# Expert gate and up biases as one 96-row, three-part bf16 table, with the SBUF scratch layout rearranged around it

A Trainium2 kernel in raw Bass, reviewed for correctness before it was run.

## The reference

~~~python
import jax, jax.numpy as jnp
from jax import lax
import numpy as np
D_MODEL = 1024
BATCH = 1
SEQ = 256
DEPTH = 1
DEC_BATCH = 1
DEC_SEQ = 64
PAST_LEN = 128
CHUNK = 64
LEFT_CHUNKS = 8
ATT_WINDOW = LEFT_CHUNKS * CHUNK
BAND = ATT_WINDOW + CHUNK
N_HEADS = 16
HEAD_DIM = 64
D_ATT = N_HEADS * HEAD_DIM
MAX_REL = 128
N_REL = 2 * MAX_REL + 1
D_CONV = D_MODEL
CONV_WIDTH = 31
N_EXPERTS = 32
TOP_K = 4
D_EXPERT = D_MODEL
SWIGLU_LIMIT = 7.0
SWIGLU_ALPHA = 1.702
MOE_BLOCK = 128
LN_EPS = 1e-5
NEG_INF = -1e30
DN_ALPHA = (2 * DEPTH) ** 0.25
DN_BETA = (8 * DEPTH) ** -0.25
C_IN = 3 * D_ATT + 2 * D_CONV + 2 * D_MODEL
SPLITS = (D_ATT, 2 * D_ATT, 3 * D_ATT, 3 * D_ATT + D_CONV, 3 * D_ATT + 2 * D_CONV,
          3 * D_ATT + 2 * D_CONV + D_MODEL)
kernel_name = 'streaming_band_attn_conformer_conv_moe'
def layer_norm(x, g, b):
    xf = x.astype(jnp.float32)
    mu = xf.mean(-1, keepdims=True)
    var = jnp.square(xf - mu).mean(-1, keepdims=True)
    return ((xf - mu) * lax.rsqrt(var + LN_EPS)).astype(x.dtype) * g + b
def split_in_proj(x, w, b):
    h = x @ w + b
    q, k, v, ua, ub, ga, gb = jnp.split(h, SPLITS, axis=-1)
    hs = x.shape[:-1] + (N_HEADS, HEAD_DIM)
    u = ua * jax.nn.sigmoid(ub)
    return q.reshape(hs), k.reshape(hs), v.reshape(hs), u, ga, gb
def band_attention(q, k, v, q_pos, k_pos, rel_bias):
    s = jnp.einsum('bqhd,bkhd->bhqk', q, k).astype(jnp.float32) * (HEAD_DIM ** -0.5)
    rel = jnp.clip(q_pos[:, None] - k_pos[None, :], -MAX_REL, MAX_REL) + MAX_REL
    s = s + rel_bias[:, rel].astype(jnp.float32)[None]
    q_chunk = q_pos[:, None] // CHUNK
    k_chunk = k_pos[None, :] // CHUNK
    allowed = (k_pos[None, :] >= 0) & (k_chunk <= q_chunk) & (k_chunk >= q_chunk - LEFT_CHUNKS)
    s = jnp.where(allowed[None, None], s, NEG_INF)
    p = jax.nn.softmax(s, axis=-1).astype(v.dtype)
    return jnp.einsum('bhqk,bkhd->bqhd', p, v)
def conv_branch(u_ext, w_dw, b_dw, g, b, w_pw):
    y = lax.conv_general_dilated(u_ext, w_dw[:, None, :], window_strides=(1,), padding='VALID',
                                 dimension_numbers=('NWC', 'WIO', 'NWC'),
                                 feature_group_count=D_CONV) + b_dw
    y = layer_norm(y, g, b)
    return jax.nn.silu(y) @ w_pw
def moe(x, w_router, b_router, w_gate, b_gate, w_up, b_up, w_down, b_down):
    n, d = x.shape
    logits = (x @ w_router + b_router).astype(jnp.float32)
    top_val, top_idx = lax.top_k(logits, TOP_K)
    gate = jax.nn.softmax(top_val, axis=-1).astype(x.dtype)
    nk = n * TOP_K
    n_blocks = -(-nk // MOE_BLOCK) + N_EXPERTS
    flat_e = top_idx.reshape(-1)
    flat_tok = jnp.arange(nk, dtype=jnp.int32) // TOP_K
    order = jnp.argsort(flat_e, stable=True)
    sorted_e = flat_e[order]
    counts = jnp.zeros((N_EXPERTS,), jnp.int32).at[flat_e].add(1)
    start = jnp.cumsum(counts) - counts
    padded = (counts + MOE_BLOCK - 1) // MOE_BLOCK * MOE_BLOCK
    pad_end = jnp.cumsum(padded)
    pad_start = pad_end - padded
    dest = pad_start[sorted_e] + jnp.arange(nk, dtype=jnp.int32) - start[sorted_e]
    sorted_tok = flat_tok[order]
    row_tok = jnp.full((n_blocks * MOE_BLOCK,), n, jnp.int32).at[dest].set(sorted_tok)
    block_e = jnp.minimum(jnp.searchsorted(pad_end, jnp.arange(n_blocks, dtype=jnp.int32) * MOE_BLOCK,
                                           side='right'), N_EXPERTS - 1).astype(jnp.int32)
    x_pad = jnp.concatenate([x, jnp.zeros((1, d), x.dtype)], axis=0)
    xb = x_pad[row_tok].reshape(n_blocks, MOE_BLOCK, d)
    def expert_block(args):
        xe, e = args
        gt = jnp.minimum(xe @ w_gate[e] + b_gate[e], SWIGLU_LIMIT)
        up = jnp.clip(xe @ w_up[e] + b_up[e], -SWIGLU_LIMIT, SWIGLU_LIMIT)
        h = gt * jax.nn.sigmoid(SWIGLU_ALPHA * gt) * (up + 1.0)
        return h @ w_down[e] + b_down[e]
    yb = lax.map(expert_block, (xb, block_e)).reshape(n_blocks * MOE_BLOCK, d)
    y_assign = yb[dest] * gate.reshape(-1)[order][:, None]
    return jnp.zeros_like(x).at[sorted_tok].add(y_assign)
def setup_inputs(seed: int = 0) -> dict:
    key = jax.random.key(seed)
    ks = jax.random.split(key, 32)
    f32 = jnp.float32
    def nrm(k, shape, scale):
        return jax.random.normal(k, shape, f32) * scale
    att_cache = min(ATT_WINDOW, PAST_LEN)
    w_in = nrm(ks[5], (DEPTH, D_MODEL, C_IN), D_MODEL ** -0.5)
    w_in = w_in.at[:, :, 2 * D_ATT:3 * D_ATT].multiply(DN_BETA)
    return {
        'x_prompt': nrm(ks[0], (BATCH, SEQ, D_MODEL), 1.0),
        'x_sample': nrm(ks[1], (DEC_BATCH, DEC_SEQ, D_MODEL), 1.0),
        'cache_k': nrm(ks[2], (DEPTH, DEC_BATCH, att_cache, N_HEADS, HEAD_DIM), 1.0),
        'cache_v': nrm(ks[3], (DEPTH, DEC_BATCH, att_cache, N_HEADS, HEAD_DIM), 0.5),
        'state_conv': nrm(ks[4], (DEPTH, DEC_BATCH, CONV_WIDTH - 1, D_CONV), 0.5),
        'w_in': w_in,
        'b_in': nrm(ks[6], (DEPTH, C_IN), 0.02),
        'rel_bias': nrm(ks[7], (DEPTH, N_HEADS, N_REL), 0.1),
        'w_att_o': nrm(ks[8], (DEPTH, D_ATT, D_MODEL), D_ATT ** -0.5 * DN_BETA),
        'w_dw': nrm(ks[9], (DEPTH, CONV_WIDTH, D_CONV), CONV_WIDTH ** -0.5),
        'b_dw': nrm(ks[10], (DEPTH, D_CONV), 0.02),
        'conv_ln_g': 1.0 + nrm(ks[11], (DEPTH, D_CONV), 0.02),
        'conv_ln_b': nrm(ks[12], (DEPTH, D_CONV), 0.02),
        'w_pw': nrm(ks[13], (DEPTH, D_CONV, D_MODEL), D_CONV ** -0.5 * DN_BETA),
        'w_out': nrm(ks[14], (DEPTH, D_MODEL, D_MODEL), D_MODEL ** -0.5 * DN_BETA),
        'b_out': nrm(ks[15], (DEPTH, D_MODEL), 0.02),
        'ln1_g': 1.0 + nrm(ks[16], (DEPTH, D_MODEL), 0.02),
        'ln1_b': nrm(ks[17], (DEPTH, D_MODEL), 0.02),
        'w_router': nrm(ks[18], (DEPTH, D_MODEL, N_EXPERTS), D_MODEL ** -0.5),
        'b_router': nrm(ks[19], (DEPTH, N_EXPERTS), 0.01),
        'w_gate': nrm(ks[20], (DEPTH, N_EXPERTS, D_MODEL, D_EXPERT), D_MODEL ** -0.5 * DN_BETA),
        'b_gate': nrm(ks[21], (DEPTH, N_EXPERTS, D_EXPERT), 0.02),
        'w_up': nrm(ks[22], (DEPTH, N_EXPERTS, D_MODEL, D_EXPERT), D_MODEL ** -0.5 * DN_BETA),
        'b_up': nrm(ks[23], (DEPTH, N_EXPERTS, D_EXPERT), 0.02),
        'w_down': nrm(ks[24], (DEPTH, N_EXPERTS, D_EXPERT, D_MODEL), D_EXPERT ** -0.5 * DN_BETA),
        'b_down': nrm(ks[25], (DEPTH, N_EXPERTS, D_MODEL), 0.02),
        'ln2_g': 1.0 + nrm(ks[26], (DEPTH, D_MODEL), 0.02),
        'ln2_b': nrm(ks[27], (DEPTH, D_MODEL), 0.02),
    }
def reference(x_prompt, x_sample, cache_k, cache_v, state_conv, w_in, b_in, rel_bias, w_att_o,
              w_dw, b_dw, conv_ln_g, conv_ln_b, w_pw, w_out, b_out, ln1_g, ln1_b, w_router,
              b_router, w_gate, b_gate, w_up, b_up, w_down, b_down, ln2_g, ln2_b):
    B, S, _ = x_prompt.shape
    Bd, T, _ = x_sample.shape
    W = cache_k.shape[2]
    n_chunks = S // CHUNK
    keep_p = min(ATT_WINDOW, S)
    q_pos_s = PAST_LEN + jnp.arange(T, dtype=jnp.int32)
    k_pos_s = PAST_LEN - W + jnp.arange(W + T, dtype=jnp.int32)
    xp, xs = x_prompt, x_sample
    nkp, nvp, ncp, nks, nvs, ncs = [], [], [], [], [], []
    for l in range(DEPTH):
        rb = rel_bias[l]
        q, k, v, u, ga, gb = split_in_proj(xp, w_in[l], b_in[l])
        zpad = jnp.zeros((B, ATT_WINDOW, N_HEADS, HEAD_DIM), k.dtype)
        k_ext = jnp.concatenate([zpad, k], axis=1)
        v_ext = jnp.concatenate([zpad, v], axis=1)
        def chunk_attn(c):
            start = c * CHUNK
            qc = lax.dynamic_slice_in_dim(q, start, CHUNK, axis=1)
            kc = lax.dynamic_slice_in_dim(k_ext, start, BAND, axis=1)
            vc = lax.dynamic_slice_in_dim(v_ext, start, BAND, axis=1)
            q_pos = start + jnp.arange(CHUNK, dtype=jnp.int32)
            k_pos = start - ATT_WINDOW + jnp.arange(BAND, dtype=jnp.int32)
            return band_attention(qc, kc, vc, q_pos, k_pos, rb)
        o = lax.map(chunk_attn, jnp.arange(n_chunks, dtype=jnp.int32))
        y_att = jnp.moveaxis(o, 0, 1).reshape(B, S, D_ATT) @ w_att_o[l]
        u_ext = jnp.concatenate([jnp.zeros((B, CONV_WIDTH - 1, D_CONV), u.dtype), u], axis=1)
        y_conv = conv_branch(u_ext, w_dw[l], b_dw[l], conv_ln_g[l], conv_ln_b[l], w_pw[l])
        mix = jax.nn.sigmoid(ga) * y_att + jax.nn.sigmoid(gb) * y_conv
        xp = layer_norm(DN_ALPHA * xp + mix @ w_out[l] + b_out[l], ln1_g[l], ln1_b[l])
        ff = moe(xp.reshape(B * S, D_MODEL), w_router[l], b_router[l], w_gate[l], b_gate[l],
                 w_up[l], b_up[l], w_down[l], b_down[l]).reshape(B, S, D_MODEL)
        xp = layer_norm(DN_ALPHA * xp + ff, ln2_g[l], ln2_b[l])
        nkp.append(k[:, S - keep_p:])
        nvp.append(v[:, S - keep_p:])
        ncp.append(u_ext[:, S:])
        q, k, v, u, ga, gb = split_in_proj(xs, w_in[l], b_in[l])
        k_ext = jnp.concatenate([cache_k[l], k], axis=1)
        v_ext = jnp.concatenate([cache_v[l], v], axis=1)
        o = band_attention(q, k_ext, v_ext, q_pos_s, k_pos_s, rb)
        y_att = o.reshape(Bd, T, D_ATT) @ w_att_o[l]
        u_ext = jnp.concatenate([state_conv[l], u], axis=1)
        y_conv = conv_branch(u_ext, w_dw[l], b_dw[l], conv_ln_g[l], conv_ln_b[l], w_pw[l])
        mix = jax.nn.sigmoid(ga) * y_att + jax.nn.sigmoid(gb) * y_conv
        xs = layer_norm(DN_ALPHA * xs + mix @ w_out[l] + b_out[l], ln1_g[l], ln1_b[l])
        ff = moe(xs.reshape(Bd * T, D_MODEL), w_router[l], b_router[l], w_gate[l], b_gate[l],
                 w_up[l], b_up[l], w_down[l], b_down[l]).reshape(Bd, T, D_MODEL)
        xs = layer_norm(DN_ALPHA * xs + ff, ln2_g[l], ln2_b[l])
        nks.append(k_ext[:, T:])
        nvs.append(v_ext[:, T:])
        ncs.append(u_ext[:, T:])
    y_prompt = xp
    y_sample = xs
    new_k_prompt = jnp.stack(nkp, axis=0)
    new_v_prompt = jnp.stack(nvp, axis=0)
    new_conv_prompt = jnp.stack(ncp, axis=0)
    new_k_sample = jnp.stack(nks, axis=0)
    new_v_sample = jnp.stack(nvs, axis=0)
    new_conv_sample = jnp.stack(ncs, axis=0)
    return (y_prompt, y_sample, new_k_prompt, new_v_prompt, new_conv_prompt,
            new_k_sample, new_v_sample, new_conv_sample)
_drawn_inputs = setup_inputs
def setup_inputs(seed=0):
    import zlib
    import numpy as np
    out = dict(_drawn_inputs(seed))
    spreads = {}
    factors = {'rel_bias': 33.156,
     'w_att_o': 3.248,
     'b_dw': 8.0,
     'conv_ln_g': 26.74,
     'conv_ln_b': 26.521,
     'b_out': 9.145,
     'b_router': 6.077,
     'b_gate': 8.0,
     'b_up': 28.302,
     'b_down': 6.257,
     'ln2_g': 21.938,
     'ln2_b': 24.299}
    for name, (base, spread) in spreads.items():
        noise = np.random.default_rng([zlib.crc32(name.encode()), seed]).standard_normal(out[name].shape)
        drawn = base * np.exp(spread * noise) if base else spread * noise
        out[name] = __import__('jax').numpy.asarray(drawn.astype(out[name].dtype))
    for name, factor in factors.items():
        out[name] = (out[name] * factor).astype(out[name].dtype)
    return out
~~~

## The kernel before

This version passed the check below.

Parts that the change does not touch are left out, as marked.

~~~python
from contextlib import ExitStack
import concourse.bass as bass
from concourse import mybir
ALU = mybir.AluOpType
ACT = mybir.ActivationFunctionType
AXX = mybir.AxisListType.X
F32 = mybir.dt.float32
BF16 = mybir.dt.bfloat16
F16 = mybir.dt.float16
I32 = mybir.dt.int32
U32 = mybir.dt.uint32
P = 128
D = 1024
KC = D // P
NP_, NS_ = 256, 64
T = NP_ + NS_
TT = [(0, 128), (128, 128), (256, 64)]
H, HD = 16, 64
PAIRS = H // 2
PAST = 128
KW = 31
HALO = KW - 1
UEXT = 384
US = HALO + NP_ + HALO
CONVN = NP_ + HALO + NS_
E = 32
TOPK = 4
SLOTS = 32
Q = P // SLOTS
MAXB = T // SLOTS
MAXREL = 128
NREL = 2 * MAXREL + 1
REV = 384
ALPHA = 2.0 ** 0.25
EPS = 1e-5
LIMIT = 7.0
SW_ALPHA = 1.702
SCALE = HD ** -0.5
NEG = -1e30
def encoder_step(nc, x_prompt, x_sample, cache_k, cache_v, state_conv, w_in, b_in, rel_bias, w_att_o,
                 w_dw, b_dw, conv_ln_g, conv_ln_b, w_pw, w_out, b_out, ln1_g, ln1_b, w_router, b_router,
                 w_gate, b_gate, w_up, b_up, w_down, b_down, ln2_g, ln2_b,
                 y_prompt, y_sample, new_k_p, new_v_p, new_conv_p, new_k_s, new_v_s, new_conv_s):
    rev_dram = nc.dram_tensor("rev_bias", [H, REV], F32, kind="Internal").ap()
    def rows(ap):
        return ap[0].rearrange("(c p) n -> p c n", p=P)
    w_in_v = rows(w_in).rearrange("p c (b s n) -> p c b s n", s=2, n=512)
    w_pw_v, w_att_v, w_out_v = (rows(w).rearrange("p c (s n) -> p c s n", s=2) for w in (w_pw, w_att_o, w_out))
    wg_v, wu_v = (w[0].rearrange("e (p c) n -> e p c n", p=P) for w in (w_gate, w_up))
    wd_v = w_down[0].rearrange("e (q p j) n -> e p q (j n)", q=Q, j=2)
    ck_v = cache_k[0, 0].rearrange("t h d -> t (h d)")
    cv_v = cache_v[0, 0].rearrange("t h d -> t (h d)")
    nks_v = new_k_s[0, 0].rearrange("t h d -> t (h d)")
    nvs_v = new_v_s[0, 0].rearrange("t h d -> t (h d)")
    nkp_v = new_k_p[0, 0].rearrange("(t p) h d -> p t (h d)", p=P)
    nvp_v = new_v_p[0, 0].rearrange("(t p) h d -> p t (h d)", p=P)
    ctx = ExitStack()
    with ctx:
        WB = KC * D
        S0 = 6 * WB
        SB = ctx.enter_context(nc.sbuf_tensor("SB", [P, S0 + 7902], F32))
        PS = ctx.enter_context(nc.psum_tensor("PS", [P, 8, 512], F32))
        def view(off, *dims, rows=P):
            n = 1
            for d in dims:
                n *= d
            ap = SB[0:rows, off:off + n]
            if len(dims) == 2:
                ap = ap.rearrange("p (a b) -> p a b", a=dims[0])
            if len(dims) == 3:
                ap = ap.rearrange("p (a b c) -> p a b c", a=dims[0], b=dims[1])
            return ap
        def view16(off, dt, *dims, rows=P):
            n = 1
            for d in dims:
                n *= d
            ap = SB[0:rows, off:off + (n + 1) // 2].bitcast(dt)
            if len(dims) == 2:
                ap = ap.rearrange("p (a b) -> p a b", a=dims[0])
# ... lines 80 to 83 left out
        WG, WU, WD = (wbuf[2], wbuf[0]), (wbuf[1], wbuf[5]), (wbuf[4], wbuf[3])
# ... lines 85 to 101 left out
        xtok = view(3 * WB, 3, D)
        vtok = view(3 * WB + 3072, 3, D)
        cv_tok = view(3 * WB + 6144, D)
        ckT = view(3 * WB + 7168, KC, P)
        x1T = view(3 * WB + 3072, KC, T)
        ua = view(4 * WB, KC, T)
        zc = ua
        ga = view(4 * WB + 2560, KC, T)
        gb = view(4 * WB + 5120, KC, T)
        xT = view(5 * WB, KC, T)
        mixT = xT
        ub = view(5 * WB + 2560, KC, T)
        oT = ub
        uext = view(5 * WB + 5120, KC, UEXT)
        ktok = view(5 * WB + 5120, 3, D)
        par_rows = view(5 * WB + 2560, P, rows=80)
        dw_rows = view(5 * WB + 2560 + P, D, rows=KW)
        st_rows = view(5 * WB + 2560 + P + D, D, rows=HALO)
        raw_hm = view(S0 + 2560, 2, 512)
        raw_lo = view(S0 + 3584, 2, 256)
        bout_bc = view(S0, D)
        convout = view(S0, 2, D, rows=HALO)
        pT = [view(S0 + i * 1024, 1024) for i in range(2)]
        ln1g_bc, ln1b_bc = (view(S0 + 2560 + i * 1024, D) for i in range(2))
        xs = view(S0, 2560)
        yacc = view(S0 + 2560, 2560)
        M0 = S0 + 5120
        tin = view(M0, 256)
        xg = view(M0 + 256, 2, Q, SLOTS)
        hT = view(M0 + 512, 2, Q, SLOTS)
        ysb = view(M0 + 768, 256)
        scat = view(M0 + 1024, T)
        bias_hm = view16(M0 + 1344, BF16, 2, 2, 256)
        bias_lo = view16(M0 + 2522, BF16, 2, 256)
        ident = view(M0 + 1856, P)
        iota = view(M0 + 1984, E)
        gates = view(M0 + 2016, 3, E)
        rank = view(M0 + 2112, 3, E)
        rankT = view16(M0 + 2208, F16, T, rows=E)
        tbl = SB[E:E + 1, M0 + 2208:M0 + 2242].bitcast(I32)
        order = SB[E:E + 1, M0 + 2242:M0 + 2274].bitcast(I32)
        nblk = SB[E:E + 1, M0 + 2274:M0 + 2306].bitcast(I32)
        tbl3 = SB[E:E + 1, M0 + 2306:M0 + 2322].bitcast(I32)
        sel = view(M0 + 2368, 3, SLOTS)
        hot = view16(M0 + 2464, BF16, 2)
        hot16 = view16(M0 + 2465, F16, 2, rows=E)
        slotno = view(M0 + 2778, 1)
        slotcol = view(M0 + 2466, MAXB)
        slotbase = view(M0 + 2476, MAXB)
        eps_c = view(M0 + 2486, 1)
        gcol = view(M0 + 2487, 3)
        onehot = view(M0 + 2490, E)
        wr = view(M0 + 512, KC, E)
        br_bc = view(M0 + 256, E)
        sm = M0 + 1024
        stats = view(sm, 3, 12)
        mv = view(sm + 36, 3, 2)
        rstd = view(sm + 42, 3)
        shift = view(sm + 45, 3)
        nmax = view(sm + 48, 12)
        psumr = view(sm + 60, 12)
        rsum = view(sm + 72, 12)
        R0 = S0 + 2560
        lg = view(R0, 3, E)
        top8 = view(R0 + 96, 3, 8)
        idx8 = view(R0 + 120, 3, 8).bitcast(U32)
        idxf = view(R0 + 144, 3 * TOPK)
        e4 = view(R0 + 168, 3, 4)
        ssum = view(R0 + 180, 3)
        rs4 = view(R0 + 184, 3)
        ntop = view(R0 + 188, 3)
        term = view(R0 + 192, 3, TOPK, E)
        chosen = view16(R0 + 576, BF16, 3, E)
        cnt = view(R0 + 752, E, rows=1)
        nb = view(R0 + 784, E, rows=1)
        sel0 = view(R0 + 2208, 3, SLOTS)
        one_r = view(R0 + 816, E, rows=1)
        starts = view(R0 + 848, E + 2, rows=1)
        three = view(R0 + 1432, E // 2, rows=1)
        above_n = view(R0 + 882, E, MAXB, rows=1)
        tri = view16(R0 + 2048, BF16, P)
        ones16 = view16(R0 + 2112, BF16, P)
        R1 = R0 + 1200
        key = view(R1, E, rows=E)
# ... lines 186 to 192 left out
        def sem(name):
            if name not in sems:
                sems[name] = ctx.enter_context(nc.semaphore(name))
# ... lines 196 to 204 left out
        def weights(v, e):
            return v[bass.ds(e, 1)].rearrange("a p c n -> p (a c) n")
        def by_chunk(row):
            return row.rearrange("p (q c) -> p q c", c=KC)
        def x_part(tt, half):
            if tt < 2:
                return xs[:, D * tt + 512 * half:D * tt + 512 * half + 512]
            return xs[64 * half:64 * half + 64, 2 * D:2 * D + 512]
        block = ctx.enter_context(nc.Block())
        @block.sync
        def _(sp):
            for tt in range(2):
                sp.dma_start(xtok[:, tt, :], x_prompt[0, P * tt:P * tt + P, :]).then_inc(sem(f"x{tt}_in"), 16)
            sp.dma_start(xtok[0:NS_, 2, :], x_sample[0]).then_inc(sem("x2_in"), 16)
            for s in range(2):
                sp.dma_start(ring[s], w_in_v[:, :, 3, s, :]).then_inc(sem(f"ring{s}"), 16)
            sp.dma_start(ck_tok, ck_v).then_inc(sem("ck_in"), 16)
            sp.dma_start(cv_tok, cv_v).then_inc(sem("cv_in"), 16)
            sp.dma_start(bv_bc, b_in[:, 2 * D:3 * D].broadcast_to([P, D])).then_inc(sem("bv_in"), 16)
            sp.dma_start(bout_bc, b_out.broadcast_to([P, D])).then_inc(sem("bout_in"), 16)
            for k in range(Q):
                r, c = slice(32 * k, 32 * k + 32), slice(256 * k, 256 * k + 256)
                two = slice(512 * (k // 2), 512 * (k // 2) + 512)
                for which, b in enumerate((b_gate, b_up)):
                    sp.dma_start(raw_hm[r, which, :], b[0, :, two]).then_inc(sem("bias_in"), 16)
                    sp.dma_start(raw_lo[r, which, :], b[0, :, c]).then_inc(sem("bias_in"), 16)
                sp.dma_start(ysb[r, :], b_down[0, :, c]).then_inc(sem("bdown_in"), 16)
            def group(s, src, user, count):
                sp.wait_ge(sem(user), count)
                sp.dma_start(ring[s], src).then_inc(sem(f"ring{s}"), 16)
            with sp.Fori(1, 4) as i:
                for s in range(2):
                    group(s, w_in_v[:, :, bass.ds(i + 3, 1), s, :].rearrange("p c a n -> p c (a n)"), "proj_mm", i * 8 + (4 * s - 4))
            with sp.Fori(4, 6) as i:
                for s in range(2):
                    group(s, w_in_v[:, :, bass.ds(i - 4, 1), s, :].rearrange("p c a n -> p c (a n)"), "proj_mm", i * 8 + (4 * s - 4))
            for s in range(2):
                group(s, w_in_v[:, :, 2, s, :], "proj_mm", 44 + 4 * s)
            sp.dma_start(nks_v[0:PAST - NS_], ck_v[NS_:PAST]).then_inc(sem("kv_out"), 16)
            sp.dma_start(nvs_v[0:PAST - NS_], cv_v[NS_:PAST]).then_inc(sem("kv_out"), 16)
            sp.wait_ge(sem("convout_ready"), 4)
            sp.dma_start(new_conv_p[0, 0], convout[:, 0, :]).then_inc(sem("conv_out"), 16)
            sp.dma_start(new_conv_s[0, 0], convout[:, 1, :]).then_inc(sem("conv_out"), 16)
            def bias_rows(k):
                return bass.AP(tensor=rev_dram.tensor, offset=k * (H // 2) * REV, ap=[[1, P], [REV, H // 2], [1, 2 * P]])
            sp.wait_ge(sem("rev_out"), 16)
            sp.dma_start(relb[0], bias_rows(0)).then_inc(sem("relb0_in"), 16)
# ... lines 252 to 262 left out
            sp.wait_ge(sem("o_mm"), PAIRS)
            sp.wait_ge(sem("bias_ready"), 1)
            sp.dma_start(ln1g_bc, ln1_g.broadcast_to([P, D])).then_inc(sem("ln1_in"), 16)
            sp.dma_start(ln1b_bc, ln1_b.broadcast_to([P, D])).then_inc(sem("ln1_in"), 16)
            sp.dma_start(wr, w_router[0].rearrange("(p c) n -> p c n", p=P)).then_inc(sem("wr_in"), 16)
            sp.dma_start(br_bc, b_router.broadcast_to([P, E])).then_inc(sem("wr_in"), 16)
            for s in range(2):
                group(s, w_out_v[:, :, s, :], "ao_mm", 4 * (s + 1))
# ... lines 271 to 285 left out
            with sp.Fori(1, E // 2) as q:
                for par in range(2):
                    used = sp.value_load(tbl[0:1, bass.ds(q * 2 + (par - 1), 1)], min_val=1, max_val=200)
                    e = sp.value_load(order[0:1, bass.ds(q * 2 + par, 1)], min_val=0, max_val=E - 1)
                    load_halves(sp, WG[par], weights(wg_v, e), f"wg{par}", ["gate_half", "gate_done"], used)
                    load_halves(sp, WU[par], weights(wu_v, e), f"wu{par}", ["up_half", "up_done"], used)
                    load_halves(sp, WD[par], weights(wd_v, e), f"wd{par}", ["down_half", "down_done"], used)
            used = sp.value_load(tbl[0:1, E - 1:E], min_val=1, max_val=200)
            sp.wait_ge(sem("gate_done"), used)
            sp.dma_start(WG[0][:, 0, :], ln2_g.broadcast_to([P, D])).then_inc(sem("ln2_in"), 16)
            sp.dma_start(WG[0][:, 1, :], ln2_b.broadcast_to([P, D])).then_inc(sem("ln2_in"), 16)
            for tt in range(2):
                sp.wait_ge(sem("y_ready"), tt + 1)
# ... lines 299 to 305 left out
        def _(pool):
            n = [0]
            def link(ins):
                n[0] += 1
                ins.then_inc(sem("pool_chain"), 1)
                pool.wait_ge(sem("pool_chain"), n[0])
            pool.sem_inc(sem("proj_evac"), 4)
            pool.sem_inc(sem("yadd"), 3)
            for name in ("gsig", "h_ready", "y_sb", "hT_ready", "bc_mm", "gath_mm", "sel_ready"):
                pool.sem_inc(sem(name), 1)
            link(pool.memset(ident, 0.0))
            pool.affine_select(ident, ident, pattern=[[-1, P]], compare_op=ALU.not_equal, fill=1.0,
                               base=0, channel_multiplier=1).then_inc(sem("ident_ready"), 1)
            pool.memset(mean_w, 1.0 / D).then_inc(sem("consts"), 1)
            pool.memset(eps_c, EPS).then_inc(sem("consts"), 1)
            pool.memset(uext[:, :, 0:HALO], 0.0).then_inc(sem("uext_zero"), 1)
            pool.iota(iota, [[1, E]], base=0, channel_multiplier=0,
                      allow_small_or_imprecise_dtypes=True).then_inc(sem("iota_ready"), 1)
            pool.iota(slotbase, [[SLOTS, MAXB]], base=0, channel_multiplier=0,
                      allow_small_or_imprecise_dtypes=True).then_inc(sem("iota_ready"), 1)
            pool.wait_ge(sem("ident_ready"), 1)
            pool.wait_ge(sem("iota_ready"), 2)
            for g in range(Q):
                s = slice(32 * g, 32 * g + 32)
                pool.tensor_copy(onehot[s, :], ident[s, s]).then_inc(sem("onehot_ready"), 1)
                pool.wait_ge(sem("onehot_ready"), g + 1)
            pool.wait_ge(sem("xT_mm"), KC)
            pool.wait_ge(sem("bout_in"), 16)
            for tt, (_, r) in enumerate(TT):
                link(pool.tensor_scalar(xtok[0:r, tt, :], xtok[0:r, tt, :], ALPHA, None, ALU.mult))
                pool.tensor_tensor(xtok[0:r, tt, :], xtok[0:r, tt, :], bout_bc[0:r], ALU.add).then_inc(sem("xr_ready"), 1)
                pool.wait_ge(sem("xr_ready"), tt + 1)
            pool.wait_ge(sem("bias_in"), 256)
            hm = bias_hm.rearrange("p w h n -> p w (h n)")
            link(pool.tensor_copy(hm, raw_hm))
            link(pool.tensor_tensor(raw_hm, raw_hm, hm, ALU.subtract))
            for r in (slice(32, 64), slice(96, 128)):
                link(pool.tensor_copy(hm[r], raw_hm[r]))
            for part in range(2):
                link(pool.tensor_copy(bias_lo, raw_lo))
                link(pool.tensor_tensor(raw_lo, raw_lo, bias_lo, ALU.subtract))
            pool.tensor_copy(bias_lo, raw_lo).then_inc(sem("bias_ready"), 1)
            pool.wait_ge(sem("bias_ready"), 1)
            link(pool.memset(tri, 1.0))
            pool.affine_select(tri, tri, pattern=[[1, P]], compare_op=ALU.is_ge, fill=0.0,
                               base=0, channel_multiplier=-1).then_inc(sem("tri_ready"), 1)
            pool.memset(ones16, 1.0).then_inc(sem("tri_ready"), 1)
            pool.wait_ge(sem("tri_ready"), 2)
            pool.wait_ge(sem("rank_ready"), 1)
            link(pool.tensor_tensor(sel0, rank[:, :, 0:1].broadcast_to([P, 3, SLOTS]),
                                    iota.rearrange("p (a s) -> p a s", a=1).broadcast_to([P, 3, SLOTS]), ALU.subtract))
            pool.tensor_scalar(sel0, sel0, 0.0, None, ALU.is_equal).then_inc(sem("sel0_ready"), 1)
            pool.wait_ge(sem("tables_done"), 1)
            with pool.Fori(0, E) as k:
                first = pool.value_load(tbl[0:1, bass.ds(k, 1)], min_val=0, max_val=200)
                blocks = pool.value_load(nblk[0:1, bass.ds(k, 1)], min_val=1, max_val=MAXB)
                e = pool.value_load(order[0:1, bass.ds(k, 1)], min_val=0, max_val=E - 1)
                with pool.Fori(0, blocks) as b:
                    i = first + b
                    pool.wait_ge(sem("gath_mm"), i + 1)
                    pool.wait_ge(sem("sel_ready"), i + 1)
                    pool.wait_ge(sem("tables_done"), 1)
                    pool.tensor_tensor(sel, rank[:, :, bass.ds(e, 1)].broadcast_to([P, 3, SLOTS]),
                                       iota.rearrange("p (a s) -> p a s", a=1).broadcast_to([P, 3, SLOTS]),
                                       ALU.subtract).then_inc(sem("sel_diff"), 1)
                    pool.wait_ge(sem("sel_diff"), i + 1)
                    pool.wait_ge(sem("tables_done"), 1)
                    pool.tensor_tensor(sel, sel, slotbase[:, bass.ds(b, 1)].rearrange("p (a s) -> p a s", a=1).broadcast_to([P, 3, SLOTS]),
                                       ALU.subtract).then_inc(sem("sel_off"), 1)
                    pool.wait_ge(sem("tables_done"), 1)
                    pool.wait_ge(sem("sel_off"), i + 1)
                    pool.tensor_scalar(sel, sel, 0.0, None, ALU.is_equal).then_inc(sem("sel_ready"), 1)
                    pool.wait_ge(sem("bc_mm"), i + 1)
                    pool.wait_ge(sem("tables_done"), 1)
                    pool.tensor_copy(hot[:, 0:1], onehot[:, bass.ds(e, 1)]).then_inc(sem("hot_ready"), 1)
                    pool.tensor_copy(hot16[:, 0:1], onehot[0:E, bass.ds(e, 1)]).then_inc(sem("hot_ready"), 1)
            total = pool.value_load(tbl[0:1, E:E + 1], min_val=1, max_val=200)
            pool.wait_ge(sem("gath_mm"), total + 1)
            pool.wait_ge(sem("sel_ready"), total + 1)
            pool.tensor_tensor(sel, sel, sel, ALU.subtract).then_inc(sem("sel_ready"), 1)
        @block.scalar
        def _(act):
            act.dma_start(par_rows[0:56, :], b_in.rearrange("a (c p) -> (a c) p", p=P)).then_inc(sem("par_in"), 16)
            act.dma_start(par_rows[56:64, :], b_dw.rearrange("a (c p) -> (a c) p", p=P)).then_inc(sem("par_in"), 16)
            act.dma_start(par_rows[64:72, :], conv_ln_g.rearrange("a (c p) -> (a c) p", p=P)).then_inc(sem("par_in"), 16)
            act.dma_start(par_rows[72:80, :], conv_ln_b.rearrange("a (c p) -> (a c) p", p=P)).then_inc(sem("par_in"), 16)
            act.dma_start(rb_sb, rel_bias[0]).then_inc(sem("rb_in"), 16)
            for r in (slice(0, 16), slice(16, KW)):
                act.dma_start(dw_rows[r], w_dw[0, r, :]).then_inc(sem("rows_in"), 16)
            act.dma_start(st_rows, state_conv[0, 0]).then_inc(sem("rows_in"), 16)
            act.wait_ge(sem("par_ready"), 1)
            def tile(i, s, t, dst, func, col):
                act.wait_ge(sem("proj_mm"), i * 8 + (s * 4 + t + 1))
                c = s * 4 + t
                act.activation(dst[:, bass.ds(c, 1), :].rearrange("p a n -> p (a n)"), PS[:, t, 0:T], func,
                               bias=parT[:, bass.ds(col + c, 1)]).then_inc(sem("proj_evac"), 1)
            for i, (dst, func, col) in enumerate([(ua, ACT.Identity, 24), (ub, ACT.Sigmoid, 32),
                                                  (ga, ACT.Sigmoid, 40), (gb, ACT.Sigmoid, 48)]):
                if i == 1:
# ... lines 405 to 428 left out
            act.wait_ge(sem("consts"), 2)
            act.activation(rstd_c, PS[:, 5, 0:T], ACT.Sqrt, bias=eps_c).then_inc(sem("std_c"), 1)
            act.wait_ge(sem("z_norm"), 1)
            for c in range(KC):
                act.activation(zc[:, c, :], zc[:, c, :], ACT.Silu, bias=parT[:, 72 + c:73 + c],
                               scale=parT[:, 64 + c:65 + c]).then_inc(sem("z_ready"), 1)
            def exps(j):
                pr = probs[j % 2]
                act.wait_ge(sem("scores_ready"), j + 1)
                k = 6 * (j % 2)
                for a, (o, w) in enumerate([(0, 256), (256, 256), (512, 128), (640, 128), (768, 192)]):
                    ins = act.activation(pr[:, o:o + w], pr[:, o:o + w], ACT.Exp, bias=nmax[:, k + a:k + a + 1],
                                         accum_out=psumr[:, k + a:k + a + 1])
                ins.then_inc(sem("exp_done"), 1)
# ... lines 443 to 465 left out
            def std1(tt):
                r = TT[tt][1]
                act.wait_ge(sem("var1"), tt + 1)
                act.activation(rstd[0:r, tt:tt + 1], mv[0:r, tt, 1:2], ACT.Sqrt, bias=eps_c[0:r]).then_inc(sem("std1"), 1)
            def turned_x1(tt):
                act.wait_ge(sem("x1T_mm"), tt + 1)
# ... lines 472 to 481 left out
            for tt in range(3):
                act.wait_ge(sem("top_ready"), 1 + tt // 2)
                act.activation(e4[:, tt, :], top8[:, tt, 0:4], ACT.Exp, bias=ntop[:, tt:tt + 1],
                               accum_out=ssum[:, tt:tt + 1]).then_inc(sem("e4_ready"), 1)
            act.wait_ge(sem("rankT_mm"), 1)
            act.copy(rankT, PS[0:E, 5, 0:T]).then_inc(sem("rankT_ready"), 1)
            def gathered():
                act.copy(tin, PS[:, 2, 0:256]).then_inc(sem("tin_x"), 1)
# ... lines 490 to 495 left out
            act.wait_ge(sem("tables_done"), 1)
            total = act.value_load(tbl[0:1, E:E + 1], min_val=1, max_val=200)
            with act.Fori(0, total) as i:
                act.wait_ge(sem("gmin"), i + 1)
# ... lines 500 to 507 left out
                act.wait_ge(sem("down_done"), i + 1)
                act.copy(ysb, PS[:, 2, 256:512]).then_inc(sem("y_sb"), 1)
            for tt, (_, r) in enumerate(TT):
                if tt == 1:
                    act.wait_ge(sem("yadd"), total * 3 + 6)
# ... lines 513 to 515 left out
                act.wait_ge(sem("var2"), tt + 1)
                act.activation(rstd[0:r, tt:tt + 1], mv[0:r, tt, 1:2], ACT.Sqrt, bias=eps_c[0:r]).then_inc(sem("std2"), 1)
                act.wait_ge(sem("shift2"), tt + 1)
                src = yacc[:, D * tt:D * tt + D] if tt < 2 else WG[0][0:64, 4, :]
                act.activation(WG[0][0:r, 2 + tt, :], src, ACT.Identity,
                               bias=shift[0:r, tt:tt + 1], scale=rstd[0:r, tt:tt + 1]).then_inc(sem("norm2"), 1)
        @block.vector
        def _(dve):
# ... lines 524 to 533 left out
            dve.wait_ge(sem("rb_in"), 16)
            dve.tensor_copy(rev_sb[:, 2 * P:REV], rb_sb[:, NREL - 1:NREL].broadcast_to([H, REV - 2 * P]))
            dve.tensor_copy(rev_sb[:, 0:2 * P], rb_sb[:, 1:NREL]).then_inc(sem("rev_done"), 2)
            link(dve.memset(mv[:, :, :], 1.0))
# ... lines 538 to 559 left out
            with dve.Fori(1, KW) as k:
                for c in range(KC):
                    dve.wait_ge(sem("conv"), k * KC + (c + 1 - KC))
                    dve.scalar_tensor_tensor(
                        yc[:, c, :], uext[:, c, bass.ds(k, CONVN)],
                        dwT[:, c, bass.ds(k, 1)], yc[:, c, :], ALU.mult, ALU.add).then_inc(sem("conv"), 1)
            dve.wait_ge(sem("conv"), KW * KC)
            dve.tensor_reduce(y_sum, yc.rearrange("p c n -> p n c"), AXX, ALU.add).then_inc(sem("y_summed"), 1)
# ... lines 568 to 570 left out
            dve.tensor_tensor(zc[:, :, 0:NP_], yc[:, :, 0:NP_], over_chunks(PS[:, 4, 0:NP_], NP_),
                              ALU.subtract).then_inc(sem("zc_centred"), 1)
            dve.tensor_tensor(zc[:, :, NP_:T], yc[:, :, NP_ + HALO:CONVN], over_chunks(PS[:, 4, NP_ + HALO:CONVN], NS_),
                              ALU.subtract).then_inc(sem("zc_centred"), 1)
            dve.wait_ge(sem("bv_in"), 16)
            def values(s, tt):
# ... lines 577 to 679 left out
            dve.wait_ge(sem("wr_in"), 32)
            def largest(tiles, bank):
                n = tiles.stop - tiles.start
                link(dve.tensor_tensor(lg[:, tiles, :], PS[:, bank, 0:n * E].rearrange("p (t e) -> p t e", t=n),
# ... lines 684 to 755 left out
            link(dve.scalar_tensor_tensor(three, starts[:, 2:E + 2:2], 65536.0, three, ALU.mult, ALU.add))
            dve.tensor_copy(tbl3, three).then_inc(sem("tables_done"), 1)
            dve.wait_ge(sem("tables_done"), 1)
            for tt in range(2):
# ... lines 760 to 769 left out
            def add_tile(i, tt):
# ... lines 771 to 774 left out
                else:
                    y = yacc[:, 2 * D:2 * D + 512].rearrange("p (b n) -> p b n", b=2)
                    ps = PS[:, 4:6, 0:256]
                dve.scalar_tensor_tensor(y, ps, gcol[:, tt:tt + 1], y, ALU.mult, ALU.add).then_inc(sem("yadd"), 1)
            with dve.Fori(0, E) as k:
                first = dve.value_load(tbl[0:1, bass.ds(k, 1)], min_val=0, max_val=200)
                blocks = dve.value_load(nblk[0:1, bass.ds(k, 1)], min_val=1, max_val=MAXB)
                e = dve.value_load(order[0:1, bass.ds(k, 1)], min_val=0, max_val=E - 1)
                with dve.Fori(0, blocks) as b:
# ... lines 784 to 797 left out
                    dve.wait_ge(sem("tables_done"), 1)
                    dve.tensor_copy(gcol.rearrange("p (t a) -> p t a", a=1), gates[:, :, bass.ds(e, 1)]).then_inc(sem("gcol_set"), 1)
                    dve.wait_ge(sem("bc_mm"), i + 2)
                    dve.wait_ge(sem("tables_done"), 1)
# ... lines 802 to 842 left out
        def _(pe):
# ... lines 844 to 918 left out
            def scores(j):
# ... lines 920 to 932 left out
                ins.then_inc(sem("score_mm"), 1)
            def pointwise(j, part):
                s, t = j // 4, j % 4
                if part == 0:
# ... lines 937 to 956 left out
            def attend(j):
# ... lines 958 to 961 left out
                for seg in range(3):
                    for h in range(2):
                        o = PS[64 * h:64 * h + 64, 5, :]
                        d = slice(HD * (2 * j + h), HD * (2 * j + h) + HD)
                        if seg == 0:
                            ins = pe.matmul(o[:, 0:P], vtok[:, 0, d], pt[:, 512 + P * h:512 + P * h + P], start=True, stop=True)
# ... lines 968 to 971 left out
                        else:
                            pe.matmul(o[:, 2 * P:T], cv_tok[:, d], pt[:, 768 + 64 * h:832 + 64 * h], start=True, stop=False)
                            ins = pe.matmul(o[:, 2 * P:T], vtok[0:64, 2, d], pt[0:64, 896 + 64 * h:960 + 64 * h],
                                            start=False, stop=True)
                ins.then_inc(sem("o_mm"), 1)
            scores(0)
# ... lines 978 to 1061 left out
            ranked(PS[:, 7, 2 * E:3 * E], 2)
            for s, (_, r) in enumerate(TT):
                ins = pe.matmul(PS[:, 7, 3 * E:4 * E], ones16[0:r], chosen[0:r, s, :], start=(s == 0), stop=(s == 2))
            ins.then_inc(sem("rank_mm"), 1)
            for tt, (t0, r) in enumerate(TT):
                for q in range(Q):
                    ins = pe.matmul(PS[32 * q:32 * q + 32, 4, t0:t0 + r], gates[0:r, tt, :], ident[0:r, 0:r], start=True, stop=True)
# ... lines 1069 to 1073 left out
            pe.wait_ge(sem("rank_ready"), 1)
            for tt, (t0, r) in enumerate(TT):
                ins = tr(PS[0:E, 5, t0:t0 + r], rank[0:r, tt, :])
            ins.then_inc(sem("rankT_mm"), 1)
            def gather(sel):
                for tt in range(3):
                    for q in range(Q):
                        k = slice(256 * (q % 2), 256 * (q % 2) + 256)
                        r = slice(0, P) if tt < 2 else slice(64 * (q // 2), 64 * (q // 2) + 64)
                        ins = pe.matmul(PS[32 * q:32 * q + 32, 2, 0:256], sel[r, tt, :], x_part(tt, q // 2)[:, k],
                                        start=(tt == 0), stop=(tt == 2))
                ins.then_inc(sem("gath_mm"), 1)
            def turn_x(need):
                pe.wait_ge(sem("tin_x"), need)
                for j in range(2):
                    ins = tr(PS[:, 3, 256 + P * j:256 + P * j + P], tin[:, P * j:P * j + P])
                ins.then_inc(sem("trx_mm"), 1)
            def gate_or_up(bank, buf, loaded, count, which, half, done, hot_count=None):
                for c in range(KC):
                    if c % 4 == 0:
                        pe.wait_ge(sem(f"{loaded}_{c // 4}"), count)
                    if c == 4 and hot_count is not None:
                        pe.wait_ge(sem("hot_ready"), hot_count)
                    for q in range(Q):
                        ins = pe.matmul(PS[32 * q:32 * q + 32, bank, 0:256], xg[:, c % 2, c // 2, :],
                                        buf[:, c, 256 * q:256 * q + 256], start=(c == 0), stop=False)
                    if c == KC // 2 - 1:
                        ins.then_inc(sem(half), 1)
                for q in range(Q):
                    r = slice(64 * (q // 2), 64 * (q // 2) + 64)
                    pe.matmul(PS[32 * q:32 * q + 32, bank, 0:256], hot[r, 0:1].broadcast_to([64, SLOTS]), bias_hm[r, which, q % 2, :],
                              start=False, stop=False)
                for q in range(Q):
                    r = slice(32 * q, 32 * q + 32)
                    ins = pe.matmul(PS[r, bank, 0:256], hot[r, 0:1].broadcast_to([32, SLOTS]), bias_lo[r, which, :],
                                    start=False, stop=True)
                ins.then_inc(sem(done), 1)
            def combine(i, tt):
                pe.wait_ge(sem("yadd"), i * 3 + (3 + tt))
                for q in range(Q):
                    r = slice(32 * q, 32 * q + 32)
                    if tt < 2:
                        out = PS[:, 4 + q, 0:256]
                    else:
                        out = PS[64 * (q // 2):64 * (q // 2) + 64, 4 + q % 2, 0:256]
                    ins = pe.matmul(out, scat[r, TT[tt][0]:sum(TT[tt])], ysb[r, :], start=True, stop=True)
                ins.then_inc(sem("comb_mm"), 1)
            pe.wait_ge(sem("sel0_ready"), 1)
            gather(sel0)
            turn_x(1)
            pe.wait_ge(sem("tables_done"), 1)
            pe.wait_ge(sem("bias_ready"), 1)
            pe.wait_ge(sem("bdown_in"), 64)
            pe.wait_ge(sem("rankT_ready"), 1)
            with pe.Fori(0, E // 2) as q:
                three = pe.value_load(tbl3[0:1, bass.ds(q, 1)], min_val=0, max_val=200 * 65793)
                starts = [three & 255, (three >> 8) & 255, three >> 16]
                for par in range(2):
                    with pe.Fori(starts[par], starts[par + 1]) as i:
# ... lines 1133 to 1142 left out
                        pe.wait_ge(sem("tin_x"), i + 1)
                        gather(sel)
                        pe.wait_ge(sem("hT_ready"), i + 1)
                        pe.wait_ge(sem("h_ready"), i + 2)
                        for j in range(2):
                            ins = tr(PS[:, 3, P * j:P * j + P], tin[:, j:256:2])
                        ins.then_inc(sem("trh_mm"), 1)
                        who = hot16[:, 0:1].broadcast_to([E, P])
                        pe.matmul(PS[:, 0, 256:512], who, rankT[:, 0:256], start=True, stop=True)
                        pe.matmul(PS[:, 1, 256:256 + NS_], who, rankT[:, 256:T], start=True, stop=True).then_inc(sem("bc_mm"), 1)
                        combine(i, 2)
                        turn_x(i + 2)
# ... lines 1155 to 1163 left out
                        ins.then_inc(sem("down_done"), 1)
            total = pe.value_load(tbl[0:1, E:E + 1], min_val=1, max_val=200)
            pe.wait_ge(sem("y_sb"), total + 1)
            pe.wait_ge(sem("scat_ready"), total + 1)
            for tt in range(3):
                combine(total, tt)
_INS = ["x_prompt", "x_sample", "cache_k", "cache_v", "state_conv", "w_in", "b_in", "rel_bias", "w_att_o",
        "w_dw", "b_dw", "conv_ln_g", "conv_ln_b", "w_pw", "w_out", "b_out", "ln1_g", "ln1_b", "w_router",
        "b_router", "w_gate", "b_gate", "w_up", "b_up", "w_down", "b_down", "ln2_g", "ln2_b"]
_OUTS = [(1, 256, 1024), (1, 64, 1024), (1, 1, 256, 16, 64), (1, 1, 256, 16, 64), (1, 1, 30, 1024),
         (1, 1, 128, 16, 64), (1, 1, 128, 16, 64), (1, 1, 30, 1024)]
def kernel(**inputs):
# ... lines 1176 to 1178 left out
    from concourse.bass_utils import run_bass_kernel_spmd as _run
    nc = _bacc.Bacc("TRN2", target_bir_lowering=False, num_devices=1,
                    dynamic_dma_scratch_size=512)
    arrays, args = {}, []
    for name in _INS:
        a = _np.ascontiguousarray(inputs[name])
        arrays[f"in_{name}_dram"] = a
        args.append(nc.dram_tensor(f"in_{name}_dram", a.shape, _mybir.dt.from_np(a.dtype), kind="ExternalInput").ap())
    for i, shape in enumerate(_OUTS):
        args.append(nc.dram_tensor(f"out_{i}_dram", shape, _mybir.dt.float32, kind="ExternalOutput").ap())
# ... lines 1189 to 1192 left out
~~~

## The change

The gate and up biases are added to the expert sums by one-hot matmuls over bf16 pieces of the fp32 tables. The new version stacks the high, middle and low pieces of all 32 experts on partitions 0–31, 32–63 and 64–95. One 96-row matmul per output quadrant then replaces a 64-row and a 32-row matmul. Partitions 96–127 beside the first table now hold the transposed ranks and the block tables, so the larger bias storage costs only 93 more words per partition.

~~~diff
--- before.py
+++ after.py
@@ -57,9 +57,9 @@
     ctx = ExitStack()
     with ctx:
         WB = KC * D
         S0 = 6 * WB
-        SB = ctx.enter_context(nc.sbuf_tensor("SB", [P, S0 + 7902], F32))
+        SB = ctx.enter_context(nc.sbuf_tensor("SB", [P, S0 + 7995], F32))
         PS = ctx.enter_context(nc.psum_tensor("PS", [P, 8, 512], F32))
         def view(off, *dims, rows=P):
             n = 1
             for d in dims:
@@ -116,10 +116,9 @@
         ktok = view(5 * WB + 5120, 3, D)
         par_rows = view(5 * WB + 2560, P, rows=80)
         dw_rows = view(5 * WB + 2560 + P, D, rows=KW)
         st_rows = view(5 * WB + 2560 + P + D, D, rows=HALO)
-        raw_hm = view(S0 + 2560, 2, 512)
-        raw_lo = view(S0 + 3584, 2, 256)
+        raw = view(S0 + 2560, 2, D, rows=96)
         bout_bc = view(S0, D)
         convout = view(S0, 2, D, rows=HALO)
         pT = [view(S0 + i * 1024, 1024) for i in range(2)]
         ln1g_bc, ln1b_bc = (view(S0 + 2560 + i * 1024, D) for i in range(2))
@@ -130,28 +129,28 @@
         xg = view(M0 + 256, 2, Q, SLOTS)
         hT = view(M0 + 512, 2, Q, SLOTS)
         ysb = view(M0 + 768, 256)
         scat = view(M0 + 1024, T)
-        bias_hm = view16(M0 + 1344, BF16, 2, 2, 256)
-        bias_lo = view16(M0 + 2522, BF16, 2, 256)
+        bias = [view16(M0 + o, BF16, Q, 256, rows=96) for o in (1344, 2362)]
         ident = view(M0 + 1856, P)
         iota = view(M0 + 1984, E)
         gates = view(M0 + 2016, 3, E)
         rank = view(M0 + 2112, 3, E)
-        rankT = view16(M0 + 2208, F16, T, rows=E)
-        tbl = SB[E:E + 1, M0 + 2208:M0 + 2242].bitcast(I32)
-        order = SB[E:E + 1, M0 + 2242:M0 + 2274].bitcast(I32)
-        nblk = SB[E:E + 1, M0 + 2274:M0 + 2306].bitcast(I32)
-        tbl3 = SB[E:E + 1, M0 + 2306:M0 + 2322].bitcast(I32)
-        sel = view(M0 + 2368, 3, SLOTS)
-        hot = view16(M0 + 2464, BF16, 2)
-        hot16 = view16(M0 + 2465, F16, 2, rows=E)
-        slotno = view(M0 + 2778, 1)
-        slotcol = view(M0 + 2466, MAXB)
-        slotbase = view(M0 + 2476, MAXB)
-        eps_c = view(M0 + 2486, 1)
-        gcol = view(M0 + 2487, 3)
-        onehot = view(M0 + 2490, E)
+        low = slice(96, 128)
+        rankT = SB[low, M0 + 1344:M0 + 1504].bitcast(F16)
+        tbl = SB[96:97, M0 + 1504:M0 + 1538].bitcast(I32)
+        order = SB[96:97, M0 + 1538:M0 + 1570].bitcast(I32)
+        nblk = SB[96:97, M0 + 1570:M0 + 1602].bitcast(I32)
+        tbl3 = SB[96:97, M0 + 1602:M0 + 1618].bitcast(I32)
+        sel = view(M0 + 2208, 3, SLOTS)
+        hot = view16(M0 + 2304, BF16, 2, rows=96)
+        hot16 = SB[low, M0 + 2305:M0 + 2306].bitcast(F16)
+        slotno = view(M0 + 2874, 1)
+        slotcol = view(M0 + 2306, MAXB)
+        slotbase = view(M0 + 2316, MAXB)
+        eps_c = view(M0 + 2326, 1)
+        gcol = view(M0 + 2327, 3)
+        onehot = view(M0 + 2330, E)
         wr = view(M0 + 512, KC, E)
         br_bc = view(M0 + 256, E)
         sm = M0 + 1024
         stats = view(sm, 3, 12)
@@ -221,15 +220,13 @@
             sp.dma_start(ck_tok, ck_v).then_inc(sem("ck_in"), 16)
             sp.dma_start(cv_tok, cv_v).then_inc(sem("cv_in"), 16)
             sp.dma_start(bv_bc, b_in[:, 2 * D:3 * D].broadcast_to([P, D])).then_inc(sem("bv_in"), 16)
             sp.dma_start(bout_bc, b_out.broadcast_to([P, D])).then_inc(sem("bout_in"), 16)
+            for part in range(3):
+                for which, b in enumerate((b_gate, b_up)):
+                    sp.dma_start(raw[32 * part:32 * part + 32, which, :], b[0]).then_inc(sem("bias_in"), 16)
             for k in range(Q):
-                r, c = slice(32 * k, 32 * k + 32), slice(256 * k, 256 * k + 256)
-                two = slice(512 * (k // 2), 512 * (k // 2) + 512)
-                for which, b in enumerate((b_gate, b_up)):
-                    sp.dma_start(raw_hm[r, which, :], b[0, :, two]).then_inc(sem("bias_in"), 16)
-                    sp.dma_start(raw_lo[r, which, :], b[0, :, c]).then_inc(sem("bias_in"), 16)
-                sp.dma_start(ysb[r, :], b_down[0, :, c]).then_inc(sem("bdown_in"), 16)
+                sp.dma_start(ysb[32 * k:32 * k + 32, :], b_down[0, :, 256 * k:256 * k + 256]).then_inc(sem("bdown_in"), 16)
             def group(s, src, user, count):
                 sp.wait_ge(sem(user), count)
                 sp.dma_start(ring[s], src).then_inc(sem(f"ring{s}"), 16)
             with sp.Fori(1, 4) as i:
@@ -334,18 +331,18 @@
             for tt, (_, r) in enumerate(TT):
                 link(pool.tensor_scalar(xtok[0:r, tt, :], xtok[0:r, tt, :], ALPHA, None, ALU.mult))
                 pool.tensor_tensor(xtok[0:r, tt, :], xtok[0:r, tt, :], bout_bc[0:r], ALU.add).then_inc(sem("xr_ready"), 1)
                 pool.wait_ge(sem("xr_ready"), tt + 1)
-            pool.wait_ge(sem("bias_in"), 256)
-            hm = bias_hm.rearrange("p w h n -> p w (h n)")
-            link(pool.tensor_copy(hm, raw_hm))
-            link(pool.tensor_tensor(raw_hm, raw_hm, hm, ALU.subtract))
-            for r in (slice(32, 64), slice(96, 128)):
-                link(pool.tensor_copy(hm[r], raw_hm[r]))
-            for part in range(2):
-                link(pool.tensor_copy(bias_lo, raw_lo))
-                link(pool.tensor_tensor(raw_lo, raw_lo, bias_lo, ALU.subtract))
-            pool.tensor_copy(bias_lo, raw_lo).then_inc(sem("bias_ready"), 1)
+            pool.wait_ge(sem("bias_in"), 96)
+            for which in range(2):
+                tab = bias[which].rearrange("p q n -> p (q n)")
+                for part in range(3):
+                    for k in range(part, 3):
+                        r = slice(32 * k, 32 * k + 32)
+                        link(pool.tensor_copy(tab[r], raw[r, which, :]))
+                        if k > part:
+                            link(pool.tensor_tensor(raw[r, which, :], raw[r, which, :], tab[r], ALU.subtract))
+            pool.sem_inc(sem("bias_ready"), 1)
             pool.wait_ge(sem("bias_ready"), 1)
             link(pool.memset(tri, 1.0))
             pool.affine_select(tri, tri, pattern=[[1, P]], compare_op=ALU.is_ge, fill=0.0,
                                base=0, channel_multiplier=-1).then_inc(sem("tri_ready"), 1)
@@ -376,10 +373,10 @@
                     pool.wait_ge(sem("sel_off"), i + 1)
                     pool.tensor_scalar(sel, sel, 0.0, None, ALU.is_equal).then_inc(sem("sel_ready"), 1)
                     pool.wait_ge(sem("bc_mm"), i + 1)
                     pool.wait_ge(sem("tables_done"), 1)
-                    pool.tensor_copy(hot[:, 0:1], onehot[:, bass.ds(e, 1)]).then_inc(sem("hot_ready"), 1)
-                    pool.tensor_copy(hot16[:, 0:1], onehot[0:E, bass.ds(e, 1)]).then_inc(sem("hot_ready"), 1)
+                    pool.tensor_copy(hot[:, 0:1], onehot[0:96, bass.ds(e, 1)]).then_inc(sem("hot_ready"), 1)
+                    pool.tensor_copy(hot16[:, 0:1], onehot[low, bass.ds(e, 1)]).then_inc(sem("hot_ready"), 1)
             total = pool.value_load(tbl[0:1, E:E + 1], min_val=1, max_val=200)
             pool.wait_ge(sem("gath_mm"), total + 1)
             pool.wait_ge(sem("sel_ready"), total + 1)
             pool.tensor_tensor(sel, sel, sel, ALU.subtract).then_inc(sem("sel_ready"), 1)
@@ -1099,14 +1096,9 @@
                                         buf[:, c, 256 * q:256 * q + 256], start=(c == 0), stop=False)
                     if c == KC // 2 - 1:
                         ins.then_inc(sem(half), 1)
                 for q in range(Q):
-                    r = slice(64 * (q // 2), 64 * (q // 2) + 64)
-                    pe.matmul(PS[32 * q:32 * q + 32, bank, 0:256], hot[r, 0:1].broadcast_to([64, SLOTS]), bias_hm[r, which, q % 2, :],
-                              start=False, stop=False)
-                for q in range(Q):
-                    r = slice(32 * q, 32 * q + 32)
-                    ins = pe.matmul(PS[r, bank, 0:256], hot[r, 0:1].broadcast_to([32, SLOTS]), bias_lo[r, which, :],
+                    ins = pe.matmul(PS[32 * q:32 * q + 32, bank, 0:256], hot[:, 0:1].broadcast_to([96, SLOTS]), bias[which][:, q, :],
                                     start=False, stop=True)
                 ins.then_inc(sem(done), 1)
             def combine(i, tt):
                 pe.wait_ge(sem("yadd"), i * 3 + (3 + tt))
~~~

## The check

The check is the build for the chip, then a run in the instruction-level simulator with its race detector on. The run must end, and the outputs must be finite and agree with the reference within bounds. The ways it can end:

A. it passes
B. a data race: two accesses to the same memory (SBUF, PSUM or DRAM) that nothing orders, a PSUM bank conflict among them
C. a semaphore race: a wait that different increments can meet, or an increment or clear that is not ordered with a wait and can change what the wait sees
D. deadlock or hang: instructions wait on each other for ever, whether the build finds the cycle, the simulator stops, or the run times out
E. NaN or inf turns up in an output or on the way
F. wrong values: finite, but they differ from the reference by more than the check allows
G. a read of memory that was never written or still holds another tile's data, or an access out of bounds
H. the build refuses the kernel: no space, an operand or instruction that the hardware rules do not allow, or a check of the builder such as low-precision accumulation
I. the chip stops the program with an error

## The review, before the run

**SBUF size.** `S0` is 49152, so the tensor is 57147 fp32 words, or 228588 bytes per partition, 372 more than before. The Trainium skill's SBUF page gives 224 KiB (229376 bytes) active. Subtracting the 512 bytes set by `dynamic_dma_scratch_size` leaves 228864, so 276 bytes remain for anything the builder reserves. That is tight but positive.

**Layout in the `M0` area.**
- The first bias table is 1344–1856 on rows 0–95. On rows 96–127 of those columns lie `rankT` 1344–1504, `tbl` to 1538, `order` to 1570, `nblk` to 1602 and `tbl3` to 1618.
- `sel` is 2208–2304, starting where `rank` ends. `hot` is word 2304 on rows 0–95 and `hot16` is word 2305 on rows 96–127.
- `slotcol` 2306, `slotbase` 2316, `eps_c` 2326, `gcol` 2327 and `onehot` 2330–2362 follow without overlap.
- The second table is 2362–2874 and `slotno` is 2874. The last word used is 7994 of 7995.

**The widened `raw`.** It covers `S0`+2560 to `S0`+4608, 512 words beyond the old staging. `bout_bc`, `convout` and `pT` end by `S0`+2048. `ln1g_bc`/`ln1b_bc` share its columns, and SP waits for `bias_ready` before loading them. `tri` starts exactly at `S0`+4608. Router scratch on those columns follows the first norm. The view definitions omitted ahead of the `3 * WB` views are in a list that runs by offset, so they should lie in the earlier weight buffers.

**Loading and splitting.** Six DMAs give `bias_in` 96, and Pool waits for 96.
- For each table, part 0 copies three groups and subtracts in groups 1 and 2. Part 1 copies groups 1 and 2 and subtracts in group 2. Part 2 copies group 2.
- The groups therefore end as the high, middle and low pieces.
- Each operation goes through `link`, so Pool has waited for every completion before `pool.sem_inc(sem("bias_ready"), 1)`. A separate increment is safe here because nothing is in flight.
- SP, PE and Pool still wait for 1, and the increment has one source.

**Matmul.** `hot[:, 0:1].broadcast_to([96, SLOTS])` against `bias[which][:, q, :]` is K=96, M=32, N=256, both bf16, starting at partition 0.
- Rows e, 32+e and 64+e of `hot` are one, because each 32-row group of `onehot` is an identity. The sum is high + middle + low of expert e, columns 256q onward. That matches the weight slice `buf[:, c, 256 * q:256 * q + 256]`.
- The quadrant was opened by `start=(c == 0)`, and this matmul closes it. `done` rides on q=3, the last in PE order.

**Tables and ranks on partition 96.**
- `hot16` and `rankT` are both fp16 on 96–127, so both operands take row group 96. `combine` already used that group at q=3 with 128 output columns.
- `act.copy(rankT, PS[0:E, 5, 0:T])` moves 32 lanes to a legal quadrant start. `tbl3` is copied from partition 0 to 96, as it was formerly copied to 32.
- All readers go by name and still wait for `tables_done` or `rankT_ready`.

**Reuse per trip.** Pool overwrites `hot` and `hot16` only after `bc_mm` reaches i+1, with one seeded. That increment comes from the previous trip's broadcast matmul, which follows its gate and up matmuls. `hot_ready` still rises by two per trip. `sel` is still guarded by `gath_mm`.

**Uninitialised reads.** Both tables are fully written on 96 rows, and only column 0 of `hot` and `hot16` is read.

**Numerics.** The three-piece split is unchanged in precision. Only the grouping of the additions differs.

**Least trust.** The 276-byte SBUF margin, then the assumption that no omitted early buffer lies in `S0`+4096–4608.

A 86%, B 4%, C 1%, D 1%, E 1%, F 2%, G 1%, H 4%, I 0%
Forecast: A.

## The result

The version failed with a data race.

~~~text
RaceCondition: Serialization hazard (Pool instruction with Q7 core 6 reading SBUF partitions 96-111 then Pool instruction with Q7 core 0 reading SBUF partitions 96-111): the earlier instruction is Pool instruction #48 and engine Pool is only synchronized with Pool instructions through #47 when the current instruction issues; two Q7 cores both reading, or both writing, the same 16 SBUF partitions at the same time can corrupt data and hang the Pool engine (seen on trn2 hardware). Make the Pool engine wait for the earlier instruction's completion before it issues the current one.
Earlier instruction:
I-490 :  PL TensorScalarPtr wait:S[sel_off]>=R[Pool_tmp_467] out=[dt.float32@SB_set+56480:[[57147, 128], [1, 96]]] in=[dt.float32@SB_set+56480:[[57147, 128], [1, 96]], 0] op0=AluOpType.is_equal reverse0=False op1=AluOpType.bypass reverse1=False apply_transpose=False is_tensor_scalar_addr=False is_scalar_tensor_tensor=False is_tensor_tensor_scan=False negate_second_output=False  update:S[sel_ready]++1
Current instruction:
I-500 :  PL TensorCopy out=[dt.float16@SB_set+11085378:[[114294, 32], [1, 1]]] in=[dt.float32@SB_set:R[Pool_tmp_505][[57147, 32], [1, 1]]]  update:S[hot_ready]++1
~~~

## The repair

A later version passed the same check. Against the failing version:

~~~diff
--- before.py
+++ after.py
@@ -367,21 +367,23 @@
                                        ALU.subtract).then_inc(sem("sel_diff"), 1)
                     pool.wait_ge(sem("sel_diff"), i + 1)
                     pool.wait_ge(sem("tables_done"), 1)
                     pool.tensor_tensor(sel, sel, slotbase[:, bass.ds(b, 1)].rearrange("p (a s) -> p a s", a=1).broadcast_to([P, 3, SLOTS]),
                                        ALU.subtract).then_inc(sem("sel_off"), 1)
                     pool.wait_ge(sem("tables_done"), 1)
                     pool.wait_ge(sem("sel_off"), i + 1)
                     pool.tensor_scalar(sel, sel, 0.0, None, ALU.is_equal).then_inc(sem("sel_ready"), 1)
                     pool.wait_ge(sem("bc_mm"), i + 1)
+                    pool.wait_ge(sem("sel_ready"), i + 2)
                     pool.wait_ge(sem("tables_done"), 1)
                     pool.tensor_copy(hot[:, 0:1], onehot[0:96, bass.ds(e, 1)]).then_inc(sem("hot_ready"), 1)
                     pool.tensor_copy(hot16[:, 0:1], onehot[low, bass.ds(e, 1)]).then_inc(sem("hot_ready"), 1)
+                    pool.wait_ge(sem("hot_ready"), i * 2 + 2)
             total = pool.value_load(tbl[0:1, E:E + 1], min_val=1, max_val=200)
             pool.wait_ge(sem("gath_mm"), total + 1)
             pool.wait_ge(sem("sel_ready"), total + 1)
             pool.tensor_tensor(sel, sel, sel, ALU.subtract).then_inc(sem("sel_ready"), 1)
         @block.scalar
         def _(act):
             act.dma_start(par_rows[0:56, :], b_in.rearrange("a (c p) -> (a c) p", p=P)).then_inc(sem("par_in"), 16)
             act.dma_start(par_rows[56:64, :], b_dw.rearrange("a (c p) -> (a c) p", p=P)).then_inc(sem("par_in"), 16)
             act.dma_start(par_rows[64:72, :], conv_ln_g.rearrange("a (c p) -> (a c) p", p=P)).then_inc(sem("par_in"), 16)
~~~

## Which parts matter

Each of these was run through the same check:

- only the part of the repair at lines 376 to 376 (from `pool.wait_ge(sem("tables_done"), 1)`) of the failing version: failed with a data race, as before
- only the part of the repair at lines 379 to 379 (from `total = pool.value_load(tbl[0:1, E:E + 1], min_val=1, max_val=200)`) of the failing version: failed with a data race, as before

## Why

**The fault.** The change moves the `hot16` copy from partitions 0–31 to partitions 96–127:

`pool.tensor_copy(hot16[:, 0:1], onehot[low, bass.ds(e, 1)]).then_inc(sem("hot_ready"), 1)`

Shortly before it, Pool issues `pool.tensor_scalar(sel, sel, 0.0, None, ALU.is_equal).then_inc(sem("sel_ready"), 1)` on all 128 partitions. These are the two instructions in the message. The earlier one starts at word 56480, which is `M0` + 2208, the start of `sel`. The later one writes fp16 offset 11085378, which is partition 96, word `M0` + 2305, the place of `hot16`.

No bytes overlap: the columns differ. The conflict is over who serves the partitions. The tool puts core 6 on partitions 96–111 for the 128-row instruction and core 0 on the same partitions for the copy. So in its model, cores are counted from the partition where an operand starts. A 32-row copy starting at 96 is served by cores 0 and 1, while cores 6 and 7 may still be at work there for `sel`.

In the first trip (`i` = 0), nothing between the two waits for the comparison:
- The `sel_off` wait comes before the comparison, and it is why Pool is synchronised through #47 only.
- `bc_mm` is seeded with 1 and PE raises it once per trip, so in the first trip `i + 1` is met by the seed.
- `tables_done` was met before the loop.

The old copy read `onehot[0:E, ...]`. Counted from partition 0, cores 0 and 1 serve those partitions in both instructions. The new 96-row `hot` copy also starts at 0, so cores 0–5 stay on their usual partitions.

**The repair.** `pool.wait_ge(sem("sel_ready"), i + 2)` orders the reported pair. `sel_ready` is seeded with 1 and gains one per trip, so `i + 2` means this trip's comparison has completed.

`pool.wait_ge(sem("hot_ready"), i * 2 + 2)` orders the other edge. `hot_ready` is not seeded and gains two per trip, so both copies of this trip are complete. Without it, the next 128-row instruction on `sel` can put cores 6 and 7 on partitions where cores 0 and 1 still run the copy. That instruction is the first subtract of the next trip, or `pool.tensor_tensor(sel, sel, sel, ALU.subtract)` after the loop.

The next trip's own waits do not cover this. Its `sel_ready` count `i + 2` comes from the comparison before the copy. Its `gath_mm` count `i + 2` is reached by the gather before the loop, or by the PE trip before the copy's own.

The partial runs show that both lines are needed: each alone still failed with a data race. With only the `hot_ready` wait, the reported pair stays unordered. With only the `sel_ready` wait, the edge from the copy to the next `sel` instruction stays open.

Both lines cure the fault, because each makes Pool wait for completion, which is what the message asks for. No wait is needed between `hot` and `hot16`: the repaired version has none and passes. The bias split, the matmul and the rest of the layout have nothing to do with the failure.

**Not settled.** The messages of the partial runs are not printed, so the pair reported with only the first wait is inferred from the counts. Numerical agreement of the new bias table is shown only by the later version passing.

## On a chip

The tool message says that two Q7 cores both reading, or both writing, the same 16 partitions at once can corrupt data and hang the Pool engine, and that this was seen on trn2 hardware, so harm on a chip is possible. That rests on the message; no run here shows how often this kernel's timing would hit it. The Trainium skill's "GPSIMD Engine Reference" supports the missing order, since consecutive Pool instructions are no barrier between cores, but it describes stale reads and not this conflict.

## The review in hindsight

The step that fell short is "Pool overwrites `hot` and `hot16` only after `bc_mm` reaches i+1, with one seeded." That sentence is true, but it checks Pool against PE and stops. The review does not ask what, beyond Pool's program order, separates the comparison on `sel` from the `hot16` copy. The move to partition 96 was judged for storage overlap, for PE ("so both operands take row group 96"), for the quadrant start on ScalarE and for the `tbl3` copy, but not for the Q7 cores.

The fixed core-to-partition map in the skill page would not by itself have exposed this. The code held a hint. The four copies `pool.tensor_copy(onehot[s, :], ident[s, s])` do not depend on each other, yet each is followed by `pool.wait_ge(sem("onehot_ready"), g + 1)`. The per-group bias copies, old and new, go through `link`. Among the printed Pool instructions, the other neighbours issued without a completion wait start at partition 0, as far as their operands' definitions are printed. The new `hot16` copy is the one that starts elsewhere with no wait on either side.

The checks of layout, splitting and counts are not contradicted by any run. The SBUF margin, named as least trustworthy, was not where the check stopped.

## What to carry to other kernels

When a change moves a Pool operand to another start partition, check the Pool instructions before and after it, even where no bytes overlap. By its message, the checker here counts Q7 cores from the operand's start, so neighbours whose operands have different starts can put two cores on the same 16 partitions. Put a completion wait on both edges: into the shifted instruction, and out of it into the next one that touches the same partitions from another start, the loop's back edge included. A wait that the seed already meets does not order this trip's instruction.
